# A change to a kernel

A Trainium2 kernel in raw Bass. Each change is traced through the code before it is run; then its result is given, and at the end why.

## The inputs

From the reference program:

~~~python
D_MODEL = 1024
BATCH = 1
SEQ = 512
DEPTH = 2
CHUNK = 64
Q_BLOCK = 128
EPS = 1e-6
ROPE_THETA = 10000.0
CONV_DIM = D_MODEL
CONV_W = 3
SSD_HEADS = 16
SSD_HEAD_DIM = 64
SSD_DIM = SSD_HEADS * SSD_HEAD_DIM
SSD_GROUPS = 2
SSD_STATE = 64
SSD_CONV_W = 4
SSD_CONV_DIM = SSD_DIM + 2 * SSD_GROUPS * SSD_STATE
IN_EVEN = 3 * CONV_DIM + SSD_DIM + SSD_CONV_DIM + SSD_HEADS
MIX_EVEN = CONV_DIM + SSD_DIM
DIFF_HEADS = 8
DIFF_HEAD_DIM = 64
D_FF = 2816
N_EXPERTS = 8
TOP_K = 2
MOE_BLOCK = 128
N_EVEN = (DEPTH + 1) // 2
N_ODD = DEPTH // 2
kernel_name = "hybrid_conv_ssd_diffattn_moe_trunk"
~~~

The reference program's inputs, by name, type and shape:

~~~text
x: float32 [1, 512, 1024]
even_norm_mix: float32 [1, 1024]
even_w_in: float32 [1, 1024, 5392]
even_conv_w: float32 [1, 3, 1024]
ssd_conv_w: float32 [1, 4, 1280]
ssd_conv_b: float32 [1, 1280]
ssd_dt_bias: float32 [1, 16]
ssd_a_log: float32 [1, 16]
ssd_d: float32 [1, 16]
ssd_norm_g: float32 [1, 1024]
even_w_out: float32 [1, 2048, 1024]
even_norm_ffn: float32 [1, 1024]
ffn_w_gate: float32 [1, 1024, 2816]
ffn_w_up: float32 [1, 1024, 2816]
ffn_w_down: float32 [1, 2816, 1024]
odd_norm_mix: float32 [1, 1024]
attn_w_qkv: float32 [1, 1024, 3072]
attn_q_norm: float32 [1, 64]
attn_k_norm: float32 [1, 64]
attn_lambda_q1: float32 [1, 64]
attn_lambda_k1: float32 [1, 64]
attn_lambda_q2: float32 [1, 64]
attn_lambda_k2: float32 [1, 64]
attn_sub_norm: float32 [1, 128]
attn_w_o: float32 [1, 1024, 1024]
odd_norm_ffn: float32 [1, 1024]
moe_w_router: float32 [1, 1024, 8]
moe_w_gate: float32 [1, 8, 1024, 2816]
moe_w_up: float32 [1, 8, 1024, 2816]
moe_w_down: float32 [1, 8, 2816, 1024]
~~~

## The kernel

This version passes the check below. Parts that the changes do not touch are left out, as marked.

~~~python
import math
import numpy as np
import concourse.bass as bass
from concourse import mybir
F32 = mybir.dt.float32
F32R = mybir.dt.float32r
BF16 = mybir.dt.bfloat16
I32 = mybir.dt.int32
U32 = mybir.dt.uint32
ALU = mybir.AluOpType
ACT = mybir.ActivationFunctionType
AX = mybir.AxisListType
P = 128
D = 1024
SEQ = 512
NT = SEQ // P
KD = D // P
EPS = 1e-6
LINE = 1024
INFO = 8
ROW = D + INFO
# ... lines 22 to 37 left out
GROUP = 32
# ... lines 39 to 48 left out
S_CHUNKS = 6
S_RAW = 8
# ... lines 51 to 75 left out
def build_trunk(nc, t, h_slots):
# ... lines 77 to 82 left out
    x_sb, o = place("x_sb", [P, NT, D], F32, 0)
# ... lines 84 to 90 left out
    gain, o = place("gain", [P, D], F32, o)
    htmp, o = place("htmp", [P, D], F32, o)
    ident, o = place("ident", [P, P], F32, o)
    t_incl, o = place("t_incl", [P, P], F32, o)
    t_gt, o = place("t_gt", [P, P], F32, o)
    ones, o = place("ones", [P, P], F32, o)
# ... lines 97 to 99 left out
    scratch = (o + LINE - 1) // LINE * LINE
    xbcT, o = place("xbcT", [P, XBC_TILES, SEQ], F32, scratch)
# ... lines 102 to 118 left out
    w_dt = cbm[:].rearrange("p a (b c) -> p (a b) c", c=GROUP)
    o_xs = scratch + XBC_TILES * SEQ * 4 + NT * D * 4
# ... lines 121 to 124 left out
    x_feat, _ = place("x_feat", [P, KD, SEQ], F32, scratch + XBC_TILES * SEQ * 4)
    root_sb, root_sq = gain[:, 0:SEQ], gain[:, SEQ:2 * SEQ]
    y_gain, _ = place("y_gain", [P, D], F32, scratch)
    htmp3, o2 = place("htmp3", [P, D], F32, scratch + 65536 - D * 4)
    normed = {2: (htmp, htmp3), 3: (htmp, htmp3)}
    ff_hi, o = place("ff_hi", [P, HALF_FT, SEQ], F32R, scratch)
# ... lines 131 to 133 left out
    q_tok, o = place("q_tok", [P, NT, D], F32, scratch)
    k_tok, o = place("k_tok", [P, NT, D], F32, o)
    v_tok, o = place("v_tok", [P, NT, D], F32, o)
    trig, o = place("trig", [P, NT, 2, 32], F32, o)
    rot_c, o = place("rot_c", [P, 2, NT, HD], F32, o)
    rot_s, o = place("rot_s", [P, 2, NT, HD], F32, o)
    att_small, o = place("att_small", [P, 8 * HD], F32, o)
    head_ss, o = place("head_ss", [P, 64], F32, o)
    rot_tmp, rot_sum = htmp[:, 0:SEQ], htmp[:, SEQ:2 * SEQ]
    sq_tmp, _ = place("sq_tmp", [P, SEQ], F32, scratch + 65536 - 4096)
    qT, o = place("qT", [P, KD, SEQ], F32, o_b)
    kT, o = place("kT", [P, KD, SEQ], F32, o)
    probs, o = place("probs", [P, 2, 2, SEQ], F32, scratch)
    diff, o = place("diff", [P, 2, SEQ], F32, o)
    diffT, o = place("diffT", [P, 2, SEQ], F32, o)
    soft, o = place("soft", [P, 4, 8], F32, scratch + 65536)
    mask, _ = place("mask", [P, P + 64], BF16, o)
    o_tok, o = place("o_tok", [P, NT, D], F32, scratch + NT * D * 4)
    h_tok, _ = place("h_tok", [P, NT, ROW], F32, 5 * NT * D * 4 - NT * INFO * 4)
    hT, _ = place("hT", [P, KD, SEQ], F32, 3 * NT * D * 4)
    sq_dump, _ = place("sq_dump", [P, D], F32, scratch)
    ps = nc.alloc_psum_tensor("ps", [P, 8, 512], F32)
    def tile_of(n, j):
        return NT - 1 - j if n == 4 else j
    def flat(ap):
        return ap.bitcast(F32)
    sems = {}
    def sem(name):
        sems[name] = nc.alloc_semaphore(name)
# ... lines 163 to 171 stand in the diff
    feat_hi, feat_lo, diag_made, root_spread = sem("feat_hi"), sem("feat_lo"), sem("diag_made"), sem("root_spread")
    rms_done, h_ready = sem("rms_done"), sem("h_ready")
    turned, hi_ev, lo_ev = sem("turned"), sem("hi_ev"), sem("lo_ev")
    xbc_conv, xbc_silu = sem("xbc_conv"), sem("xbc_silu")
    dt_evac, dt_turned, dt_exp = sem("dt_evac"), sem("dt_turned"), sem("dt_exp")
    dt_made = sem("dt_made")
    z_evac = sem("z_evac")
    sums_done = sem("sums_done")
    cg_evac, cghv_ready, bg_used, ya_hi, ya_lo = (sem("cg_evac"), sem("cghv_ready"), sem("bg_used"),
                                                  sem("ya_hi"), sem("ya_lo"))
    xs_turned, c_apart, seg_done = sem("xs_turned"), sem("c_apart"), sem("seg_done")
    xs_evac, es_ready, seg_exp = sem("xs_evac"), sem("es_ready"), sem("seg_exp")
    spans_ready, xdt_ready, xw_ready = sem("spans_ready"), sem("xdt_ready"), sem("xw_ready")
    mix_ready, ssd_out, state_ready = sem("mix_ready"), sem("ssd_out"), sem("state_ready")
    dx_ready, y_evac, y_sq, y_rms = sem("dx_ready"), sem("y_evac"), sem("y_sq"), sem("y_rms")
    acc_evac, v_evac = sem("acc_evac"), sem("v_evac")
    ff_silu, ff_mul, ff_hi_done, ff_lo_done = sem("ff_silu"), sem("ff_mul"), sem("ff_hi_done"), sem("ff_lo_done")
    lam_exp, qk_sq, qk_rms, qk_ready = sem("lam_exp"), sem("qk_sq"), sem("qk_rms"), sem("qk_ready")
    qk_root = sem("qk_root")
    qkv_done, qk_turned, qk_evac = sem("qkv_done"), sem("qk_turned"), sem("qk_evac")
    scores_done, bias_ready, exp_done, diff_ready = (sem("scores_done"), sem("bias_ready"),
                                                     sem("exp_done"), sem("diff_ready"))
    diff_turned, diffT_ready, heads_out, heads_evac = (sem("diff_turned"), sem("diffT_ready"),
                                                       sem("heads_out"), sem("heads_evac"))
    o_sq, o_rms, o_normed = sem("o_sq"), sem("o_rms"), sem("o_normed")
    tile_sum = sem("tile_sum")
    moe_rms, h_made, h_turned, hT_made = sem("moe_rms"), sem("h_made"), sem("h_turned"), sem("hT_made")
    hT_last, router_ready, lgT_done, lgT_kept = sem("hT_last"), sem("router_ready"), sem("lgT_done"), sem("lgT_kept")
    items = [(pair, i) for half in range(2) for i in range(NT) for pair in range(4 * half, 4 * half + 4)]
# ... lines 201 to 221 left out
    for half in range(2):
# ... lines 223 to 233 left out
    for s, at in enumerate((scratch, scratch + 24576, NT * D * 4 + 24576, NT * D * 4)):
# ... lines 235 to 240 left out
    w_router, o = place("w_router", [P, KD, GROUP], F32, scratch + 57344)
# ... lines 242 to 245 left out
    assert o <= scratch + 65536 - D * 4
    gain_col = cols[:, R_GAIN:R_GAIN + KD]
    routed = sem("routed")
    lgT, _ = place("lgT", [P, SEQ], F32, scratch + 8192)
    moe_ss = rt[:, 0:16]
# ... lines 251 to 260 left out
    def norm_h(dve, tt):
        dve.wait_ge(moe_rms, tt + 1)
        r = moe_ss[:, 4 + tt:5 + tt]
        dve.reciprocal(r, r)
        dve.drain()
        dve.scalar_tensor_tensor(h_tok[:, tt, 0:D], x_sb[:, tt, :], r, gain[:], ALU.mult, ALU.mult).then_inc(h_made, 1)
    block = nc.Block()
    block.__enter__()
    @block.sync
    def _(sp):
        def load_x(tt):
            sp.dma_start(x_sb[:, tt, :], t["x"][0, tt * P:(tt + 1) * P, :]).then_inc(x_in[tt], 16)
        def load_features(j):
            sp.dma_start(x_feat[:, 2 * j:2 * j + 2, :],
                         t["x_features"][2 * j * P:2 * (j + 1) * P, :].rearrange("(k p) n -> p k n", p=P)).then_inc(feat_in[j], 16)
# ... lines 276 to 284 left out
        def load_gain(k):
            sp.wait_ge(h_ready, NT * (k - 1))
            sp.dma_start(gain[:], gains[k][0].partition_broadcast(P)).then_inc(gain_in, 16)
        zero_blocks = range(0, h_slots.shape[0], P)
        for u in range(N_UNITS):
# ... lines 290 to 312 left out
            if u == U_OUT + 3:
                sp.wait_ge(xs_turned, NT)
                sp.dma_start(y_gain[:], gains[1][0].partition_broadcast(P)).then_inc(gain_in, 16)
# ... lines 316 to 329 left out
    @block.tensor
    def _(pe):
# ... lines 332 to 342 left out
        def token_out(g, u0, depth, source, between=None, tiles=range(NT)):
# ... lines 344 to 389 left out
        def turn(n, tt, source):
            pe.wait_ge(h_ready, NT * (n - 1) + tt + 1)
            for half in range(2):
# ... lines 393 to 396 left out
                for j in range(4):
                    c = (4 * half + j) * P
                    mm = pe.transpose(ps[:, bank, j * P:(j + 1) * P], source(tile_of(n, tt))[:, c:c + P], ident[:])
# ... lines 400 to 470 left out
        def turn_qk(n, bank):
            source, pair = (q_tok, k_tok)[n // 8], n % 8
            pe.wait_ge(qk_ready, 4 * (n // 4) + 4)
            for tt in range(NT):
                mm = pe.transpose(ps[:, bank, tt * P:(tt + 1) * P], source[:, tt, pair * P:(pair + 1) * P], ident[:])
# ... lines 476 to 493 left out
        def turn_diff(n):
# ... lines 495 to 500 left out
            for b in range(i + 1):
                mm = pe.transpose(ps[:, 2, b * P:(b + 1) * P], diff[:, n % 2, b * P:(b + 1) * P], ident[:])
# ... lines 503 to 516 left out
        def turn_o(j, half):
# ... lines 518 to 523 left out
            for b in range(4):
                c = (4 * half + b) * P
                mm = pe.transpose(ps[:, turn_bank(j, half), b * P:(b + 1) * P], o_tok[:, j, c:c + P], ident[:])
            mm.then_inc(turned, 1)
        def out_piece(j, i, bank):
# ... lines 529 to 531 left out
            if i == 0 and 0 < j < NT - 1:
                pe.wait_ge(acc_evac, 40 + j)
# ... lines 534 to 546 left out
        def keep_clock(n):
            for _ in range(n):
                pe.matmul(ps[:, 7, 0:P], ones[:], t_incl[:], start=True, stop=True)
# ... lines 550 to 568 left out
        def spread_roots():
            pe.wait_ge(diag_made, 1)
            for tt in range(NT):
                mm = pe.matmul(ps[:, 6, tt * P:(tt + 1) * P], ones[:], root_diag[:, tt, :], start=True, stop=True)
# ... lines 573 to 576 left out
        for k in range(KD):
            g = slice(GROUP * (k % 4), GROUP * (k % 4) + GROUP)
# ... lines 579 to 591 left out
        def running_sums(i, tile):
            if (i, tile) == (3, 2):
# ... lines 594 to 598 left out
                for kind, summed in enumerate((t_incl, t_gt, ones)):
# ... lines 600 to 602 left out
        def ssd_first(c):
# ... lines 604 to 611 left out
            for f in range(KD):
                pe.transpose(ps[:, 4 + f // 4, (f % 4) * P:(f % 4 + 1) * P], xbcT[:, f, ts], ident[:])
            pe.wait_ge(c_apart, c + 1)
            pe.matmul(ps[:, 3, P:3 * P], xbcT[:, KD, ts], cbm[:].rearrange("p g t -> p (g t)"), start=True, stop=True)
            pe.transpose(ps[:, 3, 0:P], xbcT[:, KD, ts], ident[:]).then_inc(xs_turned, 1)
# ... lines 617 to 672 left out
        def turn_two(n, freed):
            pe.wait_ge(acc_evac, freed)
# ... lines 675 to 677 left out
        for half in range(2):
            u0 = U_FF + half * FF_HALF
            if half:
                pe.wait_ge(acc_evac, 12)
            else:
                first_features(2, u0, lambda i: pe.wait_ge(acc_evac, 5 + i))
# ... lines 684 to 688 left out
            if half:
                pe.wait_ge(acc_evac, 16)
# ... lines 691 to 699 left out
        first_two_by_two(3, U_QKV, lambda tt: pe.wait_ge(acc_evac, 21 + tt))
        for g in range(1, 4):
            for half in range(2):
                for i in range(4):
                    for tt in (2 * half, 2 * half + 1):
                        if i == 0:
                            pe.wait_ge(acc_evac, 24 + 4 * (g - 1) + tt + 1)
# ... lines 707 to 712 left out
        def last_keys(n):
            pe.wait_ge(acc_evac, 38 + n % 2 + 1)
# ... lines 715 to 722 left out
        for i in range(4):
            for tt in (0, 1):
                if i == 0:
                    pe.wait_ge(acc_evac, 36 + tt + 1)
# ... lines 727 to 768 left out
        pe.wait_ge(acc_evac, 43)
# ... lines 770 to 779 left out
        def turn_x(tt):
            pe.wait_ge(acc_evac, 45 + tt)
            for half in range(2):
# ... lines 783 to 785 left out
                for j in range(4):
                    c = (4 * half + j) * P
                    mm = pe.transpose(ps[:, 4 + i % 4, j * P:(j + 1) * P], x_sb[:, tt, c:c + P], ident[:])
                mm.then_inc(h_turned, 1)
        def route(tt):
            pe.wait_ge(hT_made, 2 * tt + (2 if tt < NT - 1 else 1))
            for k in range(KD):
                if tt == NT - 1 and k == 4:
                    pe.wait_ge(hT_last, 1)
                g = slice(GROUP * (k % 4), GROUP * (k % 4) + GROUP)
# ... lines 796 to 827 left out
    @block.scalar
    def _(act):
# ... lines 830 to 842 left out
        def root_mean_square(k, tt, dump):
            act.drain()
            act.activation(dump, x_sb[:, tt, :], ACT.Square, accum_out=stat[:, 8 * k + tt:8 * k + tt + 1])
# ... lines 846 to 848 left out
        def turned_high(n, hi, u0, scale=1.0, last_two=None):
# ... lines 850 to 887 left out
        for k in range(KD):
            if k % 2 == 0:
                act.wait_ge(feat_in[k // 2], 16)
# ... lines 891 to 893 left out
        for tt in range(NT):
            act.wait_ge(x_in[tt], 16)
# ... lines 896 to 899 left out
        def silu_xbc(f):
            act.wait_ge(xbc_conv, f + 1)
            act.activation(xbcT[:, f, :], xbc_acc[:, f % 2, :], ACT.Silu).then_inc(xbc_silu, 1)
# ... lines 903 to 905 left out
        for g in range(2):
# ... lines 907 to 910 left out
            for tt in range(NT):
                act.activation(zs[:, tt, 512 * g:512 * g + 512], ps[:, 4 * g + tt, :], ACT.Silu,
# ... lines 913 to 960 left out
        norm_by_tile(1, 2, U_FF, lambda tt: act.wait_ge(acc_evac, 5 + tt))
        for half in range(2):
            u0 = U_FF + half * FF_HALF
            for f in range(HALF_FT):
# ... lines 965 to 968 left out
                act.activation(ff_gate[:, n % 2, :], ps[:, HID_BANK[half] + 2 * (n % 2), :], ACT.Silu).then_inc(ff_silu, 1)
# ... lines 970 to 976 left out
        norm_by_tile(2, 3, U_QKV, lambda tt: act.wait_ge(acc_evac, 21 + tt))
# ... lines 978 to 1071 left out
        def moe_roots(tt):
            act.wait_ge(acc_evac, 45 + tt)
            act.drain()
            act.activation(sq_dump[:], x_sb[:, tt, :], ACT.Square, accum_out=moe_ss[:, tt:tt + 1])
            act.drain()
            act.activation(moe_ss[:, 4 + tt:5 + tt], moe_ss[:, tt:tt + 1], ACT.Sqrt, scale=1.0 / D,
# ... lines 1078 to 1092 left out
    @block.gpsimd
    def _(pool):
# ... lines 1095 to 1110 left out
        pool.memset(ones[:], 1.0)
        pool.memset(ident[:], 0.0)
        pool.drain()
        pool.affine_select(ident[:], ident[:], [[-1, P]], ALU.not_equal, 1.0, base=0, channel_multiplier=1)
        pool.affine_select(t_incl[:], ones[:], [[1, P]], ALU.is_ge, 0.0, base=0, channel_multiplier=-1)
        pool.affine_select(t_gt[:], ones[:], [[-1, P]], ALU.is_gt, 0.0, base=0, channel_multiplier=1)
# ... lines 1117 to 1169 left out
        for half in range(2):
# ... lines 1171 to 1196 left out
    @block.vector
    def _(dve):
# ... lines 1199 to 1206 left out
        def add_tile(g, tt, c0):
            xx = x_sb[:, tt, c0:c0 + 512]
            dve.tensor_tensor(xx, ps[:, 4 * (g % 2) + tt, :], xx, ALU.add).then_inc(acc_evac, 1)
        def norm_tile(k, n, tt):
# ... lines 1211 to 1216 left out
            dve.scalar_tensor_tensor(normed[n][tt % 2][:], x_sb[:, tt, :], r, gain[:], ALU.mult,
                                     ALU.mult).then_inc(h_ready, 1)
        def add_and_norm(k, g, last_unit):
            n = (0, 2, 3)[k]
            dve.wait_ge(gain_in, 16 * n)
# ... lines 1222 to 1238 left out
        def add_to_x(g, last_unit, c0):
            dve.wait_ge(unit_used, last_unit + 1)
            for tt in range(NT):
                xx = x_sb[:, tt, c0:c0 + 512]
                dve.tensor_tensor(xx, ps[:, 4 * (g % 2) + tt, :], xx, ALU.add).then_inc(acc_evac, 1)
# ... lines 1244 to 1258 left out
        for tt in range(NT):
# ... lines 1260 to 1263 left out
            ins = dve.tensor_scalar(root_diag[:, tt, :], ident[:], r, None, ALU.mult)
        ins.then_inc(diag_made, 1)
        dve.reduce_sum(dt_back[:], ident[:].rearrange("p (q r) -> p r q", q=4)[:, 0:SSD_HEADS, :], AX.X)
# ... lines 1267 to 1334 left out
        half = slice(64, P)
        dve.wait_ge(masks_ready, 2)
        dve.reduce_sum(own_head, ident[:].rearrange("p (q r) -> p r q", q=4)[:, 0:SSD_HEADS, :], AX.X)
# ... lines 1338 to 1440 left out
        dve.wait_ge(gain_in, 16)
# ... lines 1442 to 1454 left out
        for half in range(2):
# ... lines 1456 to 1494 left out
        for g in range(4):
            dst, i = (q_tok, k_tok)[g // 2], g // 2
            for tt in range(NT):
# ... lines 1498 to 1508 left out
                dve.tensor_tensor(tmp[:, :, 32:64], bank[:, :, 0:32],
                                  s3[:, 32:64].unsqueeze(1).to_broadcast([P, 8, 32]), ALU.mult).then_inc(acc_evac, 1)
# ... lines 1511 to 1556 left out
        def add_out(j, bank):
# ... lines 1558 to 1561 left out
            xx = x_sb[:, j, 0:512]
            dve.tensor_tensor(xx, ps[:, bank, :], xx, ALU.add).then_inc(acc_evac, 1)
# ... lines 1564 to 1588 left out
        def moe_norm(tt):
            norm_h(dve, tt)
# ... lines 1591 to 1606 left out
        dve.reduce_sum(same_expert, ident[:].rearrange("p (j r) -> p r j", j=4)[:, 0:E, :], AX.X)
        dve.drain()
        dve.tensor_tensor(w_router[:, :, 0:E], w_router[:, :, 0:E], gain_col.unsqueeze(2).to_broadcast([P, KD, E]), ALU.mult
                          ).then_inc(router_ready, 1)
        for tt in (0, 1):
            dve.wait_ge(tile_sum, 10 + tt)
            add_tile(G_WO + 1, tt, 512)
        dve.wait_ge(gain_in, 64)
        dve.wait_ge(lo_done, N_UNITS)
        moe_norm(0)
        moe_norm(1)
        dve.wait_ge(tile_sum, 12)
        add_tile(G_WO + 1, 2, 512)
        keep_logits(0)
        moe_norm(2)
        keep_logits(1)
        best_two(0)
        dve.memset(rt[:, 296:304], 1.0)
        dve.tensor_scalar(rt[:, 632:640], iota_e, -1.0, float(E - 1), ALU.mult, ALU.add)
        dve.wait_ge(unit_used, N_UNITS)
        add_tile(G_WO + 1, 3, 512)
        best_two(1)
        keep_logits(2)
        dve.wait_ge(h_turned, 8)
        dve.tensor_copy(hT[:, 4:KD, 3 * P:4 * P], ps[:, 7, :].rearrange("p (a b) -> p a b", a=4)).then_inc(hT_last, 1)
        keep_logits(3)
        back_logits(2)
        dve.max(best(2), lg(2))
        back_logits(3)
        dve.max(best(3), lg(3))
# ... lines 1637 to 1650 stand in the diff
    xT_next, o = place("xT_next", [P, KD, CAP], F32, o)
    yT, o = place("yT", [P, KD, CAP], F32, o)
    assert o <= 5 * NT * D * 4 - NT * INFO * 4
    sum_rows, o = place("sum_rows", [P, D], F32, 5 * NT * D * 4)
    sum_rows2, o = place("sum_rows2", [P, D], F32, o)
    o = 6 * NT * D * 4
    o_hid = o
    hid, o = place("hid", [P, FT, CAP], F32, o)
    silu_g, o = place("silu_g", [P, 2, CAP], F32, o)
    x_rows, o = place("x_rows", [P, ROW], F32, o)
    x_rows2, o = place("x_rows2", [P, ROW], F32, o)
    y_rows, o = place("y_rows_sb", [P, D], F32, o)
    y_rows2, o = place("y_rows2_sb", [P, D], F32, o)
    assert o <= 8 * NT * D * 4
    first_info, o2 = place("first_info", [P, 2, INFO], F32, soft_end)
    pass_info, o2 = place("pass_info", [P, 4, 2], F32, o2)
    rest_info, o2 = place("rest_info", [P, 4, 2], F32, o2)
    out_rows = out[0]
    last_rows, _ = place("last_rows", [P, D], F32, scratch + 65536 - D * 4)
    last_sums, _ = place("last_sums", [P, D], F32, 5 * NT * D * 4 + 2 * D * 4)
    place_no, o3 = place("place_no", [P, CAP], F32, scratch + 49152)
    pick, _ = place("pick", [P, NT, CAP], F32, o3)
    w_home = (scratch, scratch + 24576, NT * D * 4 + 24576, NT * D * 4)
    s_home = [w_home[i // 3] + 8192 * (i % 3) for i in range(6)] + [0, 8192]
    s_raw = [place(f"s_raw{i}", [P, 2, 1024], F32, s_home[i])[0] for i in range(S_RAW)]
    s_hi = [place(f"s_hi{i}", [P, 1024], F32R, w_home[2 + i // 3] + 8192 * (i % 3))[0] for i in range(S_HL)]
    s_lo = [place(f"s_lo{i}", [P, 1024], F32R, w_home[2 + i // 3] + 8192 * (i % 3) + 4096)[0] for i in range(S_HL)]
    s_silu, o_s = place("s_silu", [P, 2, 512], F32, 4 * NT * D * 4)
    s_hid, o_s = place("s_hid", [P, 2, 512], F32, o_s)
# ... lines 1680 to 1684 left out
    rest_silu, o_s = place("rest_silu", [P, 2, P], F32, o_s)
    rest_hid, o_s = place("rest_hid", [P, P], F32, o_s)
    rest_hidT, o_s = place("rest_hidT", [P, 2, P], F32, o_s)
    assert o_s <= o_hid + (FT + 2) * CAP * 4
    s_x1_lo, _ = place("s_x1_lo", [P, KD, P], F32R, scratch + 65536 - D * 4)
    s_x0_hi, o_s = place("s_x0_hi", [P, KD, P], F32R, 8 * NT * D * 4)
    s_x0_lo, _ = place("s_x0_lo", [P, KD, P], F32R, o_s)
    s_x_hi, s_x_lo = (s_x0_hi, s_x1_hi), (s_x0_lo, s_x1_lo)
    def cut(lo, n):
        return rt[:, lo:lo + n]
    table_spare, logits, tops = cut(8, 4), cut(16, 32), cut(48, 32)
    chosen, onehot = cut(80, 8), cut(96, 64)
    sel, rank, cnt = cut(160, 32), cut(192, 32), cut(224, 8)
    more, end, first_more = cut(232, 8), cut(240, 8), cut(248, 8)
    slot_f, gate, iota_e, iota_w, ones8 = cut(256, 8), cut(264, 8), cut(272, 8), cut(280, 16), cut(296, 8)
    key, sorted_key = cut(304, 8), cut(312, 8)
    work, gdiff = cut(320, 64), cut(384, 12)
    pass_e, pos = cut(400, 8), cut(416, 8)
    width_e, base_e, delta_e, over = cut(424, 8), cut(432, 8), cut(440, 8), cut(600, 32)
    steps, first_e, back_no = cut(448, 128), cut(88, 8), cut(632, 8)
    swap, keep, top_g, mine = cut(576, 4), cut(580, 4), cut(584, 8), cut(592, 4)
    slot_i, extra_i = idx[:, 0:8], idx[:, 16:17]
    token_f, part_no, extra_no, lower = cut(396, 4), cut(596, 1), cut(597, 1), cut(598, 1)
    gate_diff, gate_exp, sel_made, ranked = sem("gate_diff"), sem("gate_exp"), sem("sel_made"), sem("ranked")
    routing, scattered = sem("routing"), sem("scattered")
    ORDER_MADE, EXTRAS_MADE, SLOTS_MADE = 1, 2, 3
    rows_got, pool_step = sem("rows_got"), sem("pool_step")
    x_turned, x_copied, xT_made = sem("x_turned"), sem("x_copied"), sem("xT_made")
    tile_done, silu_done, hid_made = sem("tile_done"), sem("silu_done"), sem("hid_made")
    down_done, acc_read = sem("down_done"), sem("acc_read")
    y_turned, y_copied = sem("y_turned"), sem("y_copied")
    first_in, info_got = sem("first_in"), sem("info_got")
# ... lines 1717 to 1727 stand in the diff
    def infos_through(w):
        return 2 * min(w, RESTS) + max(0, w - RESTS)
    def sums_through(w):
        return 2 * min(w, RESTS) + max(0, min(w, E - 1) - RESTS)
    def small_x_turned(t):
        return 2 * WIDE + 1 + t + min(t, 1)
    def main_uses(s):
        return (WIDE * ROUNDS - s + WSLOTS - 1) // WSLOTS
    def extra_uses(s):
        return (ROUNDS - s + WSLOTS - 1) // WSLOTS
    def chunk_units(r):
        return 4 if r < S_CHUNKS - 1 else FT % 4
    def gate_unit(t, r):
        return t * S_UNITS + sum(2 * chunk_units(q) + (chunk_units(q - 1) if q else 0) for q in range(r))
    def up_unit(t, r):
        return gate_unit(t, r) + chunk_units(r)
# ... lines 1744 to 1750 stand in the diff
    def turned_bank(t, r):
        return 6 if t == 0 else 6 + r % 2
    def same_banks(t, r):
        return (t == 0 and r > 0) or (t == 1 and r <= 2)
    def wait_low(eng, u):
        eng.wait_ge(s_low, u + 1)
    def low_part(eng, u):
        eng.wait_ge(s_high, u + 1)
        return eng.tensor_tensor(s_lo[u % S_HL][:], s_raw[u // 2 % S_RAW][:, u % 2, :], s_hi[u % S_HL][:].bitcast(F32),
                                 ALU.subtract)
    def n_extra(eng):
        return eng.value_load(extra_i[0:1, :], min_val=0, max_val=EXTRA)
    @block.sync
    def _(sp):
        def load_rows(w):
            sp.dma_start(x_rows[:], h_slots[bass.ds(w * CAP, P), :]).then_inc(rows_got, 16)
            sp.dma_start(x_rows2[0:CAP2, :], h_slots[bass.ds(w * CAP + P, CAP2), :]).then_inc(rows_got, 16)
        def load_small_rows(w):
            sp.dma_start(x_rows[:], h_slots[w * CAP:w * CAP + P, :]).then_inc(rows_got, 16)
        def load_small(t):
            w = WIDE + t
            e = sp.value_load(pass_t[0:1, 0, w:w + 1], min_val=0, max_val=E - 1)
            w_gate, w_up, w_down = t_moe
            def load(u, src, n):
                q = u // 2
                if q in (0, 3):
                    sp.wait_ge(down_done, WIDE * ROUNDS - 3 + q // 3)
                if q == 6:
                    sp.wait_ge(out_begun, 16 * NT)
                if q >= S_RAW and 2 * (q - S_RAW) < S_UNITS:
                    sp.wait_ge(s_used, chunk_end(2 * (q - S_RAW)))
                elif q >= S_RAW:
                    wait_low(sp, 2 * (q - S_RAW) + 1)
                sp.dma_start(s_raw[q % S_RAW][:].rearrange("p a (b n) -> p (a b) n", n=n),
                             src.rearrange("(k p) n -> p k n", p=P)).then_inc(s_in[q % S_RAW], 16)
            for r in range(S_CHUNKS):
                c = slice(512 * r, min(512 * r + 512, FT * P))
                for u0, weight in ((gate_unit(t, r), w_gate), (up_unit(t, r), w_up)):
                    if r < S_CHUNKS - 1:
# ... lines 1790 to 1793 left out
                for q in ((r - 1,) if 1 <= r < S_CHUNKS - 1 else (r - 1, r) if r else ()):
                    for i in range(0, chunk_units(q), 2):
                        b = 4 * q + i
                        load(down_unit(t, q) + i, w_down[e, b * P:(b + 2) * P, :], D)
# ... lines 1798 to 1802 left out
        for w in range(WIDE):
            e = sp.value_load(pass_t[0:1, 0, w:w + 1], min_val=0, max_val=E - 1)
            for r in range(ROUNDS):
# ... lines 1806 to 1822 left out
                if w == 1 and r < NT:
                    if r == 0:
                        sp.wait_ge(acc_evac, 48)
                    sp.dma_start(out_rows[r * P:(r + 1) * P, :], x_sb[:, r, :]).then_inc(out_begun, 16)
# ... lines 1827 to 1830 left out
        with sp.Fori(0, EXTRA) as x:
            with sp.If(x < n):
# ... lines 1833 to 1836 left out
                sp.wait_ge(s_used, SMALL * S_UNITS)
# ... lines 1838 to 1843 left out
    @block.tensor
    def _(pe):
        def keep_clock(n, bank):
            for _ in range(n):
                pe.matmul(ps[:, bank, :], ident[:], x_sb[:, 0, 0:512], start=True, stop=True)
        keep_clock(2, 1)
        pe.wait_ge(sel_made, 1)
        pe.matmul(ps[:, 7, 64:96], ones[:], sel, start=True, stop=True)
        pe.matmul(ps[:, 7, 0:32], t_incl[:], sel, start=True, stop=False, skip_group_check=True)
        for u in range(1, NT):
            mm = pe.matmul(ps[:, 7, 8 * u:32], ones[:], sel[:, 0:32 - 8 * u], start=False, stop=(u == NT - 1),
# ... lines 1855 to 1857 left out
        pe.wait_ge(h_made, NT)
        for bank in range(3):
            for tt in range(NT):
                if bank == 0:
                    pe.wait_ge(picks_made, tt + 1)
                for k in range(3 * bank, min(3 * bank + 3, KD)):
                    mm = pe.matmul(ps[:, bank, (k % 3) * CAP:(k % 3) * CAP + FREE], h_tok[:, tt, k * P:(k + 1) * P],
# ... lines 1865 to 1868 left out
        def turn_x_main():
            for k in range(KD):
                mm = pe.transpose(ps[:, 6 + k // 4, (k % 4) * P:(k % 4 + 1) * P], x_rows[:, k * P:(k + 1) * P],
                                  ident[:])
            mm.then_inc(x_turned, 1)
        def turn_x_rest(bank=6):
            for k in range(KD):
                mm = pe.transpose(ps[:, bank, k * CAP2:(k + 1) * CAP2], x_rows2[0:CAP2, k * P:(k + 1) * P],
                                  ident[0:CAP2, 0:CAP2])
            mm.then_inc(x_turned, 1)
        def turn_y(lo, n, bank=6):
            for k in range(KD):
                mm = pe.transpose(ps[0:n, bank + k // 4, (k % 4) * P:(k % 4 + 1) * P], yT[:, k, lo:lo + n], ident[:])
            mm.then_inc(y_turned, 1)
        def hidden_tile(f, bank, s, width, first=False):
# ... lines 1884 to 1942 left out
        def small_pass(t):
            xh, xl = s_x_hi[t % 2], s_x_lo[t % 2]
            def products(out, sh, sl, u, cut, first, last):
                wh, wl = s_hi[u % S_HL][:, cut], s_lo[u % S_HL][:, cut]
                pe.matmul(out, sh, wh, start=first, stop=False, skip_group_check=True)
                pe.matmul(out, sh, wl, start=False, stop=False, skip_group_check=True)
                return pe.matmul(out, sl, wh, start=False, stop=last, skip_group_check=True)
            def rest_hidden(u0, r, half):
                n = 512 if r < S_CHUNKS - 1 else 256
                for i in range(chunk_units(r)):
                    for j in range(1024 // n):
                        k = 1024 // n * i + j
                        for c in range(n // P):
                            mm = pe.matmul(ps[GROUP * c:GROUP * c + GROUP, (3, 7)[half], 0:P], xT_rest[:, k, :],
                                           s_raw[(u0 + i) // 2 % S_RAW][:, i % 2, n * j + P * c:n * j + P * c + P],
                                           start=(k == 0), stop=(k == KD - 1), skip_group_check=True)
                return mm
            def rest_down(u0, r):
                for f in range(chunk_units(r)):
                    for c in range(4):
                        mm = pe.matmul(ps[GROUP * c:GROUP * c + GROUP, 2, 0:256],
                                       rest_hidT[:, r % 2, GROUP * f:GROUP * f + GROUP],
                                       s_raw[(u0 + f) // 2 % S_RAW][:, f % 2, 256 * c:256 * c + 256],
                                       start=(r == 0 and f == 0), stop=(4 * r + f == FT - 1), skip_group_check=True)
                return mm
            def hidden_cols(u0, r, bank, half, then=None):
                n = 512 if r < S_CHUNKS - 1 else 256
                per = 1024 // n
                for i in range(chunk_units(r)):
                    wait_low(pe, u0 + i)
                    for j in range(per):
# ... lines 1974 to 1981 stand in the diff
            def turn_hidden(r):
                g = t * S_CHUNKS + r
                pe.wait_ge(s_hid_made, g + 1)
                if g >= 2:
                    pe.wait_ge(s_hid_low, g - 1)
                if r == 2 or r == 3:
                    pe.wait_ge(s_x_low, 2 * min(t + 2, SMALL))
                if t == 0:
                    m = GROUP * chunk_units(r)
                    pe.transpose(ps[:, 3, 2 * P:2 * P + m], rest_hid[0:m, :], ident[0:m, 0:m])
                for b in range(chunk_units(r)):
                    mm = pe.transpose(ps[:, turned_bank(t, r), b * P:(b + 1) * P], s_hid[:, r % 2, b * P:(b + 1) * P], ident[:])
                mm.then_inc(s_hid_turned, 1)
            def down_rows(r, then=None):
                g = t * S_CHUNKS + r
                pe.wait_ge(s_hid_low, g + 1)
                u0 = down_unit(t, r)
                for i in range(chunk_units(r)):
                    wait_low(pe, u0 + i)
                    c = slice(i * P, (i + 1) * P)
                    for h in range(2):
                        mm = products(ps[:, h, :], s_hid_hi[:, r % 2, c], s_hid_lo[:, r % 2, c], u0 + i,
                                      slice(512 * h, 512 * h + 512), r == 0 and i == 0, 4 * r + i == FT - 1)
                    if t == 0 and i == chunk_units(r) - 1:
                        mm = rest_down(u0, r)
                    mm.then_inc(s_used, 1)
                    if then and i == 1:
                        then()
            pe.wait_ge(s_x_low, 2 * t + 2)
            if t == 0:
                pe.wait_ge(x_copied, 2 * WIDE + 1)
            for r in range(S_CHUNKS):
                g = t * S_CHUNKS + r
# ... lines 2015 to 2021 left out
                hidden_cols(gate_unit(t, r), r, gate_bank, 0, (lambda: turn_hidden(r - 1)) if r else None)
# ... lines 2023 to 2029 left out
                hidden_cols(up_unit(t, r), r, up_bank, 1)
# ... lines 2031 to 2035 left out
                if r == 2 and 0 < t < SMALL - 1:
                    pe.wait_ge(rows_got, 32 * WIDE + 16 * (t + 1))
                    pe.wait_ge(s_hid_low, g)
# ... lines 2039 to 2042 left out
                if r >= 1:
                    down_rows(r - 1, (lambda: turn_hidden(r)) if r == S_CHUNKS - 1 else None)
# ... lines 2045 to 2048 left out
            down_rows(S_CHUNKS - 1)
# ... lines 2050 to 2080 left out
    @block.scalar
    def _(act):
        act.wait_ge(gate_diff, 1)
        act.activation(gdiff[:, 4:8], gdiff[:, 0:4], ACT.Exp).then_inc(gate_exp, 1)
        act.activation(table_spare, gdiff[:, 0:4], ACT.Silu)
        for b in range(2):
            act.wait_ge(picked, b + 1)
            act.activation(xT[:, 3 * b:3 * b + 3, :], ps[:, b, 0:3 * CAP].rearrange("p (a b) -> p a b", a=3),
                           ACT.Copy).then_inc(xT_started, 1)
        def gate_act(f, bank):
            act.activation(silu_g[:, f % 2, :], ps[:, bank, 0:CAP], ACT.Silu).then_inc(silu_done, 1)
        def copy_y(dst, rows, gates, bank=6):
            for h in range(2):
                ins = act.activation(dst[0:rows, 512 * h:512 * h + 512], ps[0:rows, bank + h, :], ACT.Copy,
                                     scale=gates[0:rows, :])
            ins.then_inc(y_copied, 1)
        def copy_wide_main(w, bank=6):
            act.wait_ge(y_turned, 2 * w + 1)
            act.wait_ge(info_got, infos_through(w + 1))
            if w >= 1:
                act.wait_ge(sums_made, 2 * w - 1)
            copy_y(y_rows, P, pass_info[:, w % 3, 1:2], bank)
        def copy_wide_rest(w, bank=6):
            act.wait_ge(y_turned, 2 * w + 2)
            if w >= 1:
                act.wait_ge(sums_made, 2 * w)
            copy_y(y_rows2, CAP2, rest_info[:, w % 3, 1:2], bank)
        def small_x_high(t):
            act.wait_ge(x_turned, small_x_turned(t))
            for h in range(2):
                act.activation(s_x_hi[t % 2][:, 4 * h:4 * h + 4, :], ps[:, 6 + h, :].rearrange("p (a b) -> p a b", a=4),
                               ACT.Copy).then_inc(s_x_high, 1)
        made = [0]
        def high_parts(upto):
# ... lines 2115 to 2121 stand in the diff
                    act.wait_ge(s_used, u - S_HL + 1)
                act.activation(s_hi[u % S_HL][:], s_raw[q % S_RAW][:, u % 2, :], ACT.Copy).then_inc(s_high, 1)
                made[0] += 1
        def small_pass(t):
            def hidden_high(r):
                g = t * S_CHUNKS + r
                n = chunk_units(r) * P
                act.wait_ge(s_hid_turned, g + 1)
                if t == 0:
                    m = GROUP * chunk_units(r)
                    act.activation(rest_hidT[:, r % 2, 0:m], ps[:, 3, 2 * P:2 * P + m], ACT.Copy)
                act.activation(s_hid_hi[:, r % 2, 0:n], ps[:, turned_bank(t, r), 0:n], ACT.Copy).then_inc(s_hid_high, 1)
            for r in range(S_CHUNKS):
                g = t * S_CHUNKS + r
                n = 512 if r < S_CHUNKS - 1 else 256
                high_parts(up_unit(t, r) - 1 + S_AHEAD)
                if r == 0 and t >= 1:
                    small_y_copy(t - 1, y_rows)
                if r >= 1:
                    hidden_high(r - 1)
# ... lines 2142 to 2154 stand in the diff
                    copy_wide_main(WIDE - 1, 0)
                if r == 2 and 0 < t < SMALL - 1:
                    small_x_high(t + 1)
                if r == S_CHUNKS - 1:
                    high_parts(down_unit(t, r - 1) + S_AHEAD)
                    hidden_high(r)
                if r >= 1:
                    high_parts(down_unit(t, r - 1) + chunk_units(r - 1) - 1 + S_AHEAD)
                if t == 0 and r == 2:
                    small_x_high(1)
        def rest_y_copy():
            act.wait_ge(info_got, infos_through(RESTS))
            act.wait_ge(sums_made, 2 * WIDE)
            for c in range(4):
                ins = act.activation(y_rows2[0:GROUP, 256 * c:256 * c + 256], ps[GROUP * c:GROUP * c + GROUP, 2, 0:256],
                                     ACT.Copy)
            ins.then_inc(y_copied, 1)
            act.wait_ge(y_copied, 2 * WIDE + 1)
            act.activation(y_rows2[0:CAP2, :], y_rows2[0:CAP2, :], ACT.Copy, scale=rest_info[0:CAP2, WIDE % 3, 1:2]
                           ).then_inc(y_copied, 1)
        def small_y_copy(t, dst):
            w = WIDE + t
            act.wait_ge(s_used, (t + 1) * S_UNITS)
            act.wait_ge(info_got, infos_through(w + 1))
            if w < E - 1:
                act.wait_ge(sums_made, sums_through(w))
            for h in range(2):
                act.activation(dst[:, 512 * h:512 * h + 512], ps[:, h, :], ACT.Copy,
                               scale=pass_info[:, w % 3, 1:2]).then_inc(s_y_copied, 1)
# ... lines 2184 to 2213 left out
    @block.gpsimd
    def _(pool):
# ... lines 2216 to 2219 left out
        for j in range(2 * NT):
            pool.indirect_dma_start(h_slots, bass.IndirectOffsetOnAxis(ap=slot_i[:, j:j + 1], axis=0),
                                    h_tok[:, j % NT, :], None).then_inc(scattered, 16)
# ... lines 2223 to 2280 left out
    @block.vector
    def _(dve):
# ... lines 2283 to 2290 left out
        norm_h(dve, NT - 1)
# ... lines 2292 to 2318 left out
        dve.tensor_tensor(gdiff[:, 0:4], gdiff[:, 0:4], moe_ss[:, 4:8], ALU.mult).then_inc(gate_diff, 1)
# ... lines 2320 to 2404 left out
        dve.memset(h_tok[:, :, D:ROW], 0.0)
        dve.drain()
        for c, v in enumerate((token_f, gate[:, 4:8])):
            dve.tensor_copy(h_tok[:, :, D + c], v)
        dve.tensor_tensor(h_tok[:, :, D + 2], gate[:, 0:4], gate[:, 4:8], ALU.subtract)
        dve.tensor_copy(h_tok[:, :, D + 3], chosen[:, 0:4])
# ... lines 2411 to 2434 left out
        def copy_x_rest(dst, bank=6):
# ... lines 2436 to 2444 left out
                dve.tensor_tensor(s_x_lo[t % 2][:, 4 * h:4 * h + 4, :], ps[:, 6 + h, :].rearrange("p (a b) -> p a b", a=4),
                                  s_x_hi[t % 2][:, 4 * h:4 * h + 4, :].bitcast(F32), ALU.subtract).then_inc(s_x_low, 1)
        made = [0]
        def low_parts(upto):
            while made[0] <= min(upto, SMALL * S_UNITS - 1):
                u = made[0]
                low_part(dve, u).then_inc(s_low, 1)
                made[0] += 1
        def small_pass(t):
            def hidden_low(r):
                g = t * S_CHUNKS + r
                n = chunk_units(r) * P
                dve.wait_ge(s_hid_high, g + 1)
                dve.tensor_tensor(s_hid_lo[:, r % 2, 0:n], ps[:, turned_bank(t, r), 0:n], s_hid_hi[:, r % 2, 0:n].bitcast(F32),
                                  ALU.subtract).then_inc(s_hid_low, 1)
            for r in range(S_CHUNKS):
                g = t * S_CHUNKS + r
                n = 512 if r < S_CHUNKS - 1 else 256
                if t == 0 and r == 0:
                    low_parts(2)
                    dve.wait_ge(down_done, WIDE * ROUNDS)
                    copy_acc()
                low_parts(up_unit(t, r) - 1 + S_AHEAD)
                if r >= 1:
                    hidden_low(r - 1)
                low_parts(up_unit(t, r) + chunk_units(r) - 1 + S_AHEAD)
                dve.wait_ge(s_used, up_unit(t, r) + chunk_units(r))
                dve.wait_ge(s_silu_done, g + 1)
                if g >= 2:
# ... lines 2474 to 2479 stand in the diff
                if r == 2 and 0 < t < SMALL - 1:
                    small_x_low(t + 1)
                    main_info(WIDE + t + 1)
                if r == S_CHUNKS - 1:
                    low_parts(down_unit(t, r - 1) + S_AHEAD)
                    hidden_low(r)
                if r >= 1:
                    low_parts(down_unit(t, r - 1) + chunk_units(r - 1) - 1 + S_AHEAD)
                if t == 0 and r == 2:
                    small_x_low(1)
                    main_info(WIDE + 1)
        def add_last_rows():
            dve.wait_ge(last_got, 16)
            for h in range(2):
                dve.wait_ge(s_y_copied, 2 * (SMALL - 1) + h + 1)
                c = slice(512 * h, 512 * h + 512)
                dve.tensor_tensor(last_sums[:, c], last_rows[:, c], last_sums[:, c], ALU.add).then_inc(last_made, 1)
        for w in range(WIDE):
            for f in range(FT):
                g = w * FT + f
                dve.wait_ge(silu_done, g + 1)
                weigh_up(f, 3 + g % 3)
                if f == 14 and w + 1 < WIDE:
                    dve.wait_ge(x_turned, w * 2 + 3)
                    copy_x_main(xT_next)
                    if w == 0:
                        dve.wait_ge(first_in, 32)
                        read_info(pass_info, 0, first_info[:, 0, :], P, 0)
                        read_info(rest_info, 0, first_info[:, 1, :], CAP2, P)
# ... lines 2509 to 2548 left out
    block.__exit__(None, None, None)
# ... lines 2550 to 2583 left out
~~~

## The check

Each version is built for the chip and then run in the instruction-level simulator with its race detector on. The run must end, and the outputs must be finite and agree with the reference within bounds. A version can fail by a data race, a semaphore race, a deadlock, NaN or inf, wrong values, a read of memory that it has not written, or a refusal by the build. The simulator fills memory that was never written with NaN and refuses most reads of bytes that still belong to an earlier tile.

## Change 1, to the kernel above

~~~diff
--- before.py
+++ after.py
@@ -163,9 +163,9 @@
         return sems[name]
     unit_in = [sem(f"unit_in{i}") for i in range(RAW_SLOTS)]
     hi_done, lo_done, unit_used = sem("hi_done"), sem("lo_done"), sem("unit_used")
-    x_in = [sem(f"x_in{i}") for i in range(NT)]
+    landed = [sem(f"landed{i}") for i in range(S_RAW)]
+    x_in, feat_in = landed[0:NT], landed[NT:S_RAW]
     cols_in, small_in, gain_in = sem("cols_in"), sem("small_in"), sem("gain_in")
-    feat_in = [sem(f"feat_in{i}") for i in range(KD // 2)]
     att_in = sem("att_in")
     masks_ready, pads_ready = sem("masks_ready"), sem("pads_ready")
     slots_zeroed = sem("slots_zeroed")
@@ -1637,14 +1637,14 @@
         dve.max_index(top_i[:, 2, :], best(2), lg(2))
         dve.drain()
         dve.max_index(top_i[:, 3, :], best(3), lg(3))
-    return dict(block=block, acc_evac=acc_evac, soft_end=scratch + 65536 + 1024, h_tok=h_tok, h_made=h_made, norm_h=norm_h, moe_ss=moe_ss, scratch=scratch, x_sb=x_sb, sem=sem, place=place, ps=ps, gain=gain, gain_in=gain_in, ident=ident, ones=ones,
+    return dict(block=block, acc_evac=acc_evac, soft_end=scratch + 65536 + 1024, h_tok=h_tok, h_made=h_made, norm_h=norm_h, moe_ss=moe_ss, s_in=landed, scratch=scratch, x_sb=x_sb, sem=sem, place=place, ps=ps, gain=gain, gain_in=gain_in, ident=ident, ones=ones,
                 t_incl=t_incl, stat=stat, w_slots=w_slots, gate_in=gate_in, up_in=up_in, down_in=down_in,
                 rt=rt, idx=idx, top_i=top_i, pass_t=pass_t, load_expert_hidden=load_expert_hidden,
                 load_expert_down=load_expert_down,
                 t_moe=(t["moe_w_gate"][0], t["moe_w_up"][0], t["moe_w_down"][0]))
 def build_experts(nc, out, h_slots, acc_evac, soft_end, x_sb, sem, place, ps, gain, gain_in, ident, ones, t_incl, stat,
                   w_slots, gate_in, up_in, down_in, rt, idx, top_i, pass_t, load_expert_hidden, load_expert_down,
-                  block, h_tok, h_made, norm_h, moe_ss, scratch, t_moe):
+                  block, h_tok, h_made, norm_h, moe_ss, s_in, scratch, t_moe):
     CAP2 = CAP - P
     o = 4 * NT * D * 4
     xT, o = place("xT", [P, KD, CAP], F32, o)
@@ -1717,11 +1717,10 @@
     out_begun, sums_got, sums_made, sums_stored = sem("out_begun"), sem("sums_got"), sem("sums_made"), sem("sums_stored")
     places_ready, picks_made, picked = sem("places_ready"), sem("picks_made"), sem("picked")
     xT_started = sem("xT_started")
-    s_in = [sem(f"s_in{i}") for i in range(S_RAW)]
     s_high, s_low, s_used = sem("s_high"), sem("s_low"), sem("s_used")
     s_x_high, s_x_low = sem("s_x_high"), sem("s_x_low")
     s_silu_done, s_hid_made, s_hid_turned = sem("s_silu_done"), sem("s_hid_made"), sem("s_hid_turned")
-    s_hid_high, s_hid_low = sem("s_hid_high"), sem("s_hid_low")
+    s_hid_high, s_hid_low, rest_silu_done = sem("s_hid_high"), sem("s_hid_low"), sem("rest_silu_done")
     s_y_copied, last_got, last_made = sem("s_y_copied"), sem("last_got"), sem("last_made")
     def rows_through(w):
         return 32 * min(w, RESTS) + 16 * max(0, w - RESTS)
@@ -1744,7 +1743,7 @@
     def down_unit(t, r):
         return up_unit(t, r + 1) + chunk_units(r + 1) if r + 1 < S_CHUNKS else (t + 1) * S_UNITS - chunk_units(r)
     def chunk_end(u):
-        ends = [f(0, r) + chunk_units(r) for r in range(S_CHUNKS) for f in (gate_unit, up_unit, down_unit)]
+        ends = [f(0, r) + chunk_units(r) for r in range(S_CHUNKS) for f in (up_unit, down_unit)]
         return min(e for e in ends if e > u)
     def chunk_banks(t, r):
         return (4, 5) if t == 0 or r % 2 == 0 or (t, r) == (1, 1) else (2, 3)
@@ -1974,8 +1973,12 @@
                         k = per * i + j
                         mm = products(ps[:, bank, 0:n], xh[:, k, :], xl[:, k, :], u0 + i, slice(n * j, n * j + n),
                                       k == 0, k == KD - 1)
-                    if t == 0 and i == chunk_units(r) - 1:
-                        mm = rest_hidden(u0, r, half)
+                    if t == 0 and half and i == chunk_units(r) - 1:
+                        if r:
+                            pe.wait_ge(rest_silu_done, r)
+                            pe.wait_ge(s_hid_high, r)
+                        rest_hidden(gate_unit(t, r), r, 0)
+                        mm = rest_hidden(u0, r, 1)
                     mm.then_inc(s_used, 1)
                     if then and i == (chunk_units(r) - 1 if t == 0 else min(2, chunk_units(r) - 1)):
                         then()
@@ -2115,7 +2118,7 @@
             while made[0] <= min(upto, SMALL * S_UNITS - 1):
                 u = made[0]
                 q = u // 2
-                act.wait_ge(s_in[q % S_RAW], 16 * (q // S_RAW + 1))
+                act.wait_ge(s_in[q % S_RAW], 16 * (q // S_RAW + 2))
                 if u in (0, 3):
                     act.wait_ge(down_done, WIDE * ROUNDS - 1 + u // 3)
                 if u >= S_HL:
@@ -2142,13 +2145,14 @@
                 act.wait_ge(s_used, up_unit(t, r))
                 if g >= 2:
                     act.wait_ge(s_hid_made, g - 1)
-                if t == 0:
-                    m = GROUP * chunk_units(r)
-                    act.activation(rest_silu[0:m, r % 2, :], ps[0:m, 3, 0:P], ACT.Silu)
                 act.activation(s_silu[:, r % 2, 0:n], ps[:, chunk_banks(t, r)[0], 0:n], ACT.Silu).then_inc(s_silu_done, 1)
                 if t == 0 and r == 1:
                     copy_wide_rest(WIDE - 1, 0)
                 high_parts(up_unit(t, r) + chunk_units(r) - 1 + S_AHEAD)
+                if t == 0:
+                    m = GROUP * chunk_units(r)
+                    act.wait_ge(s_used, up_unit(t, r) + chunk_units(r))
+                    act.activation(rest_silu[0:m, r % 2, :], ps[0:m, 3, 0:P], ACT.Silu).then_inc(rest_silu_done, 1)
                 if t == 1 and r == 1:
                     rest_y_copy()
                 if t == 0 and r == 0:
@@ -2474,6 +2478,7 @@
                     dve.wait_ge(s_hid_turned, g - 1)
                 if t == 0:
                     m = GROUP * chunk_units(r)
+                    dve.wait_ge(rest_silu_done, r + 1)
                     dve.tensor_tensor(rest_hid[0:m, :], ps[0:m, 7, 0:P], rest_silu[0:m, r % 2, :], ALU.mult)
                 dve.tensor_tensor(s_hid[:, r % 2, 0:n], ps[:, chunk_banks(t, r)[1], 0:n], s_silu[:, r % 2, 0:n], ALU.mult
                                   ).then_inc(s_hid_made, 1)
~~~

### Trace

**Step 1. Hunks in order.**
- 163: `landed` holds S_RAW = 8 semaphores; `x_in` is `landed[0:4]`, `feat_in` is `landed[4:8]`.
- 1637: `s_in=landed` joins the returned dict and the signature of `build_experts`.
- 1717: the eight own `s_in` semaphores go; `rest_silu_done` is new.
- 1744: `chunk_end` drops the gate ends. It guards refills of `s_raw`.
- 1974: at t = 0 both `rest_hidden` calls (banks 3 and 7) come after the last up unit; for r > 0 PE first waits `rest_silu_done` and `s_hid_high`.
- 2115: the act wait on `s_in` becomes `16 * (q // S_RAW + 2)`.
- 2142: the rest Silu (bank 3 to `rest_silu`) moves after `high_parts`, with a wait on `s_used` and an increment.
- 2474: dve waits `rest_silu_done, r + 1` before reading `rest_silu`.

**Step 2. Counts of the shared semaphores.** `load_x(tt)` adds 16 to `x_in[tt]`; `load_features(j)` adds 16 to `feat_in[j]`, j in 0..3. Both lists have 4 entries, 8 in all. With one load each, every semaphore stands at 16 before the experts. Chunk q = 0 brings slot 0 to 32, and the wait is 16·(0+2) = 32. q = 8 gives 48 and waits 48. q = 37 (slot 5, q//8 = 4) waits 96: 16 plus five loads of 16. The counts agree. The call sites of `load_features` are left out.

**Step 3. Can an early wait be met by a late increment?** Act waits `feat_in[k // 2], 16` and `x_in[tt], 16` at its start. The first `s_raw` load follows `sp.wait_ge(down_done, WIDE * ROUNDS - 3 + q // 3)`, and `down_done` needs wide hidden tiles, which need `silu_done` from act, much later in act's order. So act has consumed the old counts before a new increment is issued. Two loads of one slot do not overlap: q + 8 waits on `s_used` or `s_low`, both downstream of `s_high`, which act raises after its `s_in` wait. The DMA rule of the Trainium skill, that two DMAs in flight on one semaphore can meet each other's waits, is kept.

**Step 4. Are gate chunks still in `s_raw` when read late?** Units at t = 0: gate 0..3, up 4..7; r = 1 gate 8..11, up 12..15, down(0) 16..19; r = 2 gate 20, up 24, down(1) 28; r = 5 gate 56, up 58, down(4) 60, down(5) 64, S_UNITS 66. The ends are now 8, 16, 20, 28, 32, ..., 60, 64, 66. The q = 8 load (slot 0, gate units 0 and 1) waits `chunk_end(0)` = 8, formerly 4. Increment 8 is on `mm = rest_hidden(u0, r, 1)`, issued after the gate read, and matmuls complete in program order. For r = 5, gate units 56 and 57 sit in q = 28; q = 36 waits 60, the increment on the last up matmul. Gate starts are all even, so `i % 2` addresses the proper half. The slots hold.

**Step 5. Do the later refills starve anyone?** The longest guarded span is gate plus up, 8 units; a slot returns after 16. Loading unit pair 2q thus needs `s_used` of at most 2q − 8. S_HL is at most 6 from its two homes of three; S_AHEAD is left out, and 6 is taken as its bound. Round 1, act's first `high_parts` reaches unit 17, q = 8, needing 8: given after round 0. Its second reaches 21, q = 10, unit 4, also 8. Round 2's tail reaches 37, q = 18, unit 20: needs 28, and PE reaches 28 with highs and lows already made in the earlier `high_parts(up end)` and dve's `low_parts(up end)`. Round 5's tail reaches 69, q = 34, unit 52: 56. At t = 1, unit 75, q = 37, unit 58: 60. Could a row load behind such a load hold the turn of x after round 2? Each changed end at or below 32 (4, 12, 24) becomes 8, 16, 28, still at or below 32, which PE has before that turn.

**Step 6. Cycle through the new waits.** r = 0: PE finishes up with `s_used` = 8 and no new wait. Act makes highs to 7 + S_AHEAD, waits 8, writes `rest_silu`, raises to 1. Dve waits 8, `s_silu_done` 1, `rest_silu_done` 1, raises `s_hid_made` to 1. r = 1: PE does gate, `turn_hidden(0)` waits `s_hid_made` 1 and raises `s_hid_turned`; act's `hidden_high(0)` precedes `act.wait_ge(s_used, 12)` and raises `s_hid_high` to 1. PE's waits for 1 and 1 before the rest matmuls are met. r = 5: PE needs 5 and 5, from act's round 4 Silu and `hidden_high(4)` after the gate. `turn_hidden(5)` in `down_rows(4)` needs `s_hid_made` 6, fed by `rest_silu_done` 6, which needs only `s_used` 60. No instruction in this chain looks forward.

**Step 7. Does act's new wait delay something PE needs earlier?** At r = 0 `copy_wide_main(WIDE - 1, 0)` now follows `s_used` 8. Before, the preceding `high_parts` already demanded `s_used` of up end + S_AHEAD − S_HL. A PE wait for that copy between gate and up would see only 4; the PE lines there are left out. `copy_wide_rest` at r = 1 stays ahead of the new wait. Nothing printed closes a cycle.

**Step 8. Bank 3.** PE writes 0:128 late in round r. Earlier readers are the rest Silu of r − 1 and the copy of `ps[:, 3, 2 * P:2 * P + m]` in `hidden_high(r - 1)`. The first is covered by `rest_silu_done, r`; the second by `s_hid_high, r`, raised on the following act instruction of a strict FIFO engine. `start=True` clears bits only, and the transposed data has been copied. In round r act reads after `s_used` reaches up end; PE next touches bank 3 in `turn_hidden(r)`, behind `s_hid_made, g + 1`, which dve raises after `rest_silu_done, r + 1`. Both directions are ordered. Per-quadrant starts at k = 0 are unchanged in form.

**Step 9. Bank 7, `rest_silu`, `rest_hid`.** Dve reads bank 7 later, but before raising `s_hid_made`; PE rewrites it in round r + 1 after `turn_hidden(r)` waited for that. The x turn into banks 6 and 7 after round 2 has its waits left out; its ordering against dve's read could only come through a semaphore that follows the read, which the change keeps. `rest_silu[r % 2]` is rewritten after `act.wait_ge(s_hid_made, g - 1)`. `rest_hid` is rewritten after dve's `hidden_low(r - 1)`, which follows the transpose through `s_hid_high`.

**Step 10. Legality.** The new matmul call and the activation have the old operands and partitions. Semaphores fall by seven: eight `s_in` and the eight old ones become eight, plus one. No space changes.

**Step 11. Weighing.** No fault is found. The riskiest new access is the late `rest_hidden(gate_unit(t, r), r, 0)`, which reads old raw slots and writes bank 3; `chunk_end` without gate ends closes the first, and `pe.wait_ge(rest_silu_done, r)` with `pe.wait_ge(s_hid_high, r)` closes the second. The remaining doubt is in unseen waits on PE and on the shared semaphores. The forecast is a pass.

Verdict before the run: it passes the check (chance of passing: 86 in 100).

### Result

The version passed the check. It also gave the right result on a Trainium2 chip.

## Why change 1 passed

A near version failed with a data race:

~~~text
PsumBankConflict: PSUM bank conflict (core 0): PE WRITE(ps) and the earlier Activation READ(ps) both use PSUM bank 3, partitions 0-31, and nothing orders them: the earlier instruction is Activation instruction #665 and engine PE is only synchronized with Activation instructions through #663.
Prior Instruction I-16720 : ACT Activation wait:S[s_hid_turned]>=1 out=[dt.float32@rest_hidT_9002_set:[[256, 128], [1, 128]]] in=[dt.float32@ps_set+1792:[[4096, 128], [1, 128]], 0, 1, 0] func=ActivationFunctionType.Copy 
[cut]
~~~

From that version to this one:

~~~diff
--- before.py
+++ after.py
@@ -1977,4 +1977,5 @@
                         if r:
                             pe.wait_ge(rest_silu_done, r)
+                            pe.wait_ge(s_hid_high, r)
                         rest_hidden(gate_unit(t, r), r, 0)
                         mm = rest_hidden(u0, r, 1)
~~~

The change moves the t = 0 write `rest_hidden(gate_unit(t, r), r, 0)` into bank 3 to after the last up unit. From r = 1 on, the ScalarE copy in `hidden_high(r - 1)`, which reads `ps[:, 3, 2 * P:2 * P + m]`, may still be running. The columns differ (0:128 against 256:384), but bank and quadrants are shared. By the Trainium skill's page on PSUM, two engines on one bank and quadrant collide whatever the columns.

`pe.wait_ge(rest_silu_done, r)` covers only the Silu of round r − 1, which stands before that copy in ScalarE's order. `pe.wait_ge(s_hid_high, r)` closes the gap: the increment is on the `s_hid_hi` activation issued just after the copy on a strict FIFO engine.

The near version lacks only this wait. Its message names a PE write and Activation #665 on bank 3, partitions 0-31, with PE synchronized only through #663. The prior instruction waits `s_hid_turned` >= 1, reads from element 1792 (3·512 + 256) and writes `rest_hidT`, so it is the copy in `hidden_high(0)`. The PE write is likely the first bank 3 matmul of round 1, since the message does not name it further.

The trace in hindsight. The forecast was right. Step 8 decided it: it named both ScalarE readers of bank 3 and tied each to its own wait; the near run reports the second of them, the copy, against the PE write. Step 5 rested on a guess, S_AHEAD taken as at most 6; the pass shows that no deadlock arises with the real value. Step 2 lacked the call sites of `load_features`, step 3 any other waiter on `x_in` or `feat_in`, step 7 the PE lines between gate and up, and step 9 the waits of the x turn at t = 0. The pass settles these for the simulator; the chip run separately gave the right result.

To carry over. When a matmul group is moved later, list every access to its PSUM bank by another engine that can now still be running, other columns included, and check that a wait covers the last of them on each engine, not just the read of the same data.
